# A change to a kernel

A Trainium2 kernel in Tile for eight cores. Each change is traced through the code before it is run; then its result is given, and at the end why.

## The inputs

From the reference program:

~~~python
D_MODEL = 1024
BATCH = 1
SEQ = 256
DEPTH = 2
SSD_HEADS = 16
SSD_HEAD_DIM = 64
SSD_WIDTH = SSD_HEADS * SSD_HEAD_DIM
SSD_GROUPS = 4
SSD_STATE = 128
CONV_K = 4
SSD_CHUNK = 128
CONV_DIM = SSD_WIDTH + 2 * SSD_GROUPS * SSD_STATE
ATT_HEADS = 16
ATT_HEAD_DIM = 64
ATT_WIDTH = ATT_HEADS * ATT_HEAD_DIM
ATT_BRANCHES = ((128, 1), (512, 4), (2048, 16))
BAND_BLOCK = 128
MIX_WIDTH = SSD_WIDTH + ATT_WIDTH
IN_PROJ = SSD_WIDTH + CONV_DIM + SSD_HEADS + 3 * ATT_WIDTH
D_FF = 2816
EPS = 1e-6
kernel_name = "hymba_ssd_dilated_macaron"
_drawn_inputs = setup_float32
def setup_float32(seed: int = 0) -> dict:
    key = jax.random.key(0)
    ks = jax.random.split(key, 24)
    f = jnp.float32
    def normal(k, shape, scale):
        return jax.random.normal(k, shape, f) * scale
    def gain(k, shape):
        return 1.0 + 0.02 * jax.random.normal(k, shape, f)
    dt = jnp.exp(jax.random.uniform(ks[10], (DEPTH, SSD_HEADS), f)
                 * (math.log(0.1) - math.log(0.001)) + math.log(0.001))
    return {
        "x": jax.random.normal(ks[0], (BATCH, SEQ, D_MODEL), f),
        "ffn1_norm": gain(ks[1], (DEPTH, D_MODEL)),
        "ffn1_w_gate": normal(ks[2], (DEPTH, D_MODEL, D_FF), D_MODEL ** -0.5),
        "ffn1_w_up": normal(ks[3], (DEPTH, D_MODEL, D_FF), D_MODEL ** -0.5),
        "ffn1_w_down": normal(ks[4], (DEPTH, D_FF, D_MODEL), D_FF ** -0.5),
        "mix_norm": gain(ks[5], (DEPTH, D_MODEL)),
        "w_in": normal(ks[6], (DEPTH, D_MODEL, IN_PROJ), D_MODEL ** -0.5),
        "conv_w": normal(ks[7], (DEPTH, CONV_K, CONV_DIM), CONV_K ** -0.5),
        "conv_b": normal(ks[8], (DEPTH, CONV_DIM), 0.02),
        "dt_bias": dt + jnp.log(-jnp.expm1(-dt)),
        "a_log": jnp.log(jax.random.uniform(ks[11], (DEPTH, SSD_HEADS), f, 1.0, 16.0)),
        "d_skip": gain(ks[12], (DEPTH, SSD_HEADS)),
        "ssd_norm": gain(ks[13], (DEPTH, SSD_WIDTH)),
        "q_norm": gain(ks[14], (DEPTH, ATT_HEAD_DIM)),
        "k_norm": gain(ks[15], (DEPTH, ATT_HEAD_DIM)),
        "w_out": normal(ks[16], (DEPTH, MIX_WIDTH, D_MODEL), MIX_WIDTH ** -0.5),
        "ffn2_norm": gain(ks[17], (DEPTH, D_MODEL)),
        "ffn2_w_gate": normal(ks[18], (DEPTH, D_MODEL, D_FF), D_MODEL ** -0.5),
        "ffn2_w_up": normal(ks[19], (DEPTH, D_MODEL, D_FF), D_MODEL ** -0.5),
        "ffn2_w_down": normal(ks[20], (DEPTH, D_FF, D_MODEL), D_FF ** -0.5),
    }
def setup_float32(seed=0):
    import zlib
    import numpy as np
    out = dict(_drawn_inputs(seed))
    spreads = {}
    factors = {'ffn1_norm': 3.906,
     'd_skip': 32.189,
     'ssd_norm': 12.201,
     'q_norm': 29.007,
     'k_norm': 28.73,
     'ffn2_norm': 5.934,
     'conv_b': 3.195,
     'a_log': 2.781}
    for name, (base, spread) in spreads.items():
        noise = np.random.default_rng([zlib.crc32(name.encode()), seed]).standard_normal(out[name].shape)
        drawn = base * np.exp(spread * noise) if base else spread * noise
        out[name] = __import__('jax').numpy.asarray(drawn.astype(out[name].dtype))
    for name, factor in factors.items():
        out[name] = (out[name] * factor).astype(out[name].dtype)
    return out
def setup_inputs():
    return {k: jnp.asarray(v).astype(jnp.bfloat16) for k, v in setup_float32(0).items()}
~~~

## The kernel

This version passes the check below.

~~~python
from concourse import mybir
import concourse.bass as bass
F32 = mybir.dt.float32
F16 = mybir.dt.float16
BF16 = mybir.dt.bfloat16
I32 = mybir.dt.int32
A = mybir.AluOpType
AF = mybir.ActivationFunctionType
AX = mybir.AxisListType.X
CORES = ("core_a", "core_b", "hbm")
EPS = 1e-6
LN2, LN3 = 0.6931471805599453, 1.0986122886681098
def input_shard_spec():
    return {
        "ffn1_w_gate": (None, None, CORES),
        "ffn1_w_up": (None, None, CORES),
        "ffn1_w_down": (None, CORES, None),
        "ffn2_w_gate": (None, None, CORES),
        "ffn2_w_up": (None, None, CORES),
        "ffn2_w_down": (None, CORES, None),
    }
def is_ap(x):
    return hasattr(x, "offset") and hasattr(x, "ap") and hasattr(x, "free_size")
def region(ap):
    dims = [(int(s), int(n)) for s, n in ap.ap]
    row = dims[0][0]
    off = int(ap.offset)
    if row <= 0:
        return ap.name, 0, 128, 0, 1 << 30
    scale = mybir.dt.size(ap.dtype)
    p0, f0 = divmod(off, row)
    ext = sum(s * (n - 1) for s, n in dims[1:])
    return ap.name, p0, p0 + dims[0][1], f0 * scale, (f0 + ext + 1) * scale
class Op:
    __slots__ = ("eng", "dur", "lat", "fn", "preds", "succs", "level", "start", "end", "bonus", "n", "at")
class Plan:
    def __init__(self):
        self.ops, self.touch, self.bonus, self.avail = [], {}, 0.0, {}
    def add(self, eng, dur, lat, fn, writes, reads):
        o = Op()
        o.eng, o.dur, o.lat, o.fn, o.bonus, o.n = eng, dur, lat, fn, self.bonus, len(self.ops)
        o.preds, o.succs, o.at = set(), [], 0.0
        for w, group in ((True, writes), (False, reads)):
            for ap in group:
                name, p0, p1, f0, f1 = region(ap)
                if name in self.avail:
                    o.at = max(o.at, self.avail[name])
                hist = self.touch.setdefault(name, [])
                for q, qw, a0, a1, b0, b1 in hist:
                    if q is not o and (w or qw) and a0 < p1 and p0 < a1 and b0 < f1 and f0 < b1:
                        o.preds.add(q)
                if w:
                    hist[:] = [e for e in hist if not (p0 <= e[2] and e[3] <= p1 and f0 <= e[4] and e[5] <= f1
                                                       and e[0] is not o)]
                hist.append((o, w, p0, p1, f0, f1))
        for q in o.preds:
            q.succs.append(o)
        self.ops.append(o)
        return o
    def schedule(self):
        for o in reversed(self.ops):
            o.level = o.dur + o.lat + max((s.level for s in o.succs), default=0.0)
        left = {o: len(o.preds) for o in self.ops}
        ready = {}
        free = {}
        for o in self.ops:
            if not left[o]:
                ready.setdefault(o.eng, []).append((o.at, o))
        order = []
        n = len(self.ops)
        while len(order) < n:
            best = None
            for e, lst in ready.items():
                if not lst:
                    continue
                f = free.get(e, 10.3)
                lo = min(max(f, r) for r, _ in lst)
                r, o = max(((r, o) for r, o in lst if max(f, r) <= lo + 0.12), key=lambda ro: (ro[1].level + ro[1].bonus, -ro[1].n))
                st = max(f, r)
                if best is None or st < best[0]:
                    best = (st, r, o, e)
            st, r, o, e = best
            ready[e].remove((r, o))
            o.start, o.end = st, st + o.dur
            free[e] = o.end
            order.append(o)
            for s in o.succs:
                left[s] -= 1
                if not left[s]:
                    t = max(max(q.end + (0.0 if q.eng == s.eng == "PE" else q.lat) for q in s.preds), s.at)
                    ready.setdefault(s.eng, []).append((t, s))
        order.sort(key=lambda o: (o.start, o.n))
        return order
class K:
    def __init__(self, tc, ins, outs):
        self.tc, self.nc, self.ins, self.outs = tc, tc.nc, ins, outs
        self.plan = Plan()
        self.tiles = {}
    def pe(self, *mms):
        nc = self.nc
        dur, writes, reads = 0.0, [], []
        for o, a, b, st, sp in mms:
            c = max(b.free_size(), 128) / 1950.0
            dur += c * 4 if b.dtype == F32 else c
            writes.append(o)
            reads += [a, b]
        def fn():
            for o, a, b, st, sp in mms:
                nc.tensor.matmul(o, a, b, start=st, stop=sp)
        self.plan.add("PE", dur, 0.2, fn, writes, reads)
    def rec(self, eng, method, args, kw):
        h = self.nc.vector if eng == "DVE" else self.nc.scalar
        writes, reads, n = [], [], 0
        for i, x in list(enumerate(args)) + list(kw.items()):
            if is_ap(x):
                (writes if i in (0, "out", "accum_out") else reads).append(x)
                n = max(n, x.free_size())
        if eng == "DVE":
            dur = 0.07 + 0.00104 * n
        else:
            dur = 0.095 + 0.00083 * n + (0.09 if "accum_out" in kw or is_ap(kw.get("bias")) else 0.0)
        self.plan.add(eng, dur, 0.14, lambda: getattr(h, method)(*args, **kw), writes, reads)
    def tt(self, out, in0, in1, op):
        self.rec("DVE", "tensor_tensor", (), dict(out=out, in0=in0, in1=in1, op=op))
    def ts(self, out, in0, s1, op0, s2=None, op1=None):
        kw = dict(out=out, in0=in0, scalar1=s1, scalar2=s2, op0=op0)
        if op1 is not None:
            kw["op1"] = op1
        self.rec("DVE", "tensor_scalar", (), kw)
    def stt(self, out, in0, scalar, in1, op0, op1):
        self.rec("DVE", "scalar_tensor_tensor", (), dict(out=out, in0=in0, scalar=scalar, in1=in1, op0=op0, op1=op1))
    def vcopy(self, out, in_):
        self.rec("DVE", "tensor_copy", (), dict(out=out, in_=in_))
    def red(self, out, in_, op, **kw):
        self.rec("DVE", "tensor_reduce", (), dict(out=out, in_=in_, axis=AX, op=op, **kw))
    def act(self, out, in_, func, **kw):
        self.rec("ACT", "activation", (out, in_, func), kw)
    def scopy(self, out, in_):
        self.rec("ACT", "copy", (out, in_), {})
    def send(self, dst, src, after, **kw):
        n = 0.2 if src.free_size() == 1 else 0.8
        def fn():
            s = self.cc.sems[self.nsem]
            self.nsem += 1
            inc = self.cc.remote_dma_broadcast_einops(dst, src, remote_sem=s, **kw)
            self.cc.wait_inc(s, inc, acquire=[after])
        self.plan.add("X", n, 0.95, fn, [after], [src])
    def st(self, name, shape, dt):
        if name not in self.tiles:
            self.tiles[name] = self.const.tile(shape, dt, name=name)
        return self.tiles[name]
    def wk(self, h, name, shape, dt):
        return self.st(f"{name}_h{h}", shape, dt)
    def rsqrt(self, h, x, scale, shape, tag):
        t = self.wk(h, tag + "t", shape, F32)
        self.act(t[:], x, AF.Ln, bias=self.eps[:], scale=float(scale))
        self.act(t[:], t[:], AF.Exp, scale=-0.5)
        return t
    def sigmoid(self, e, x, n):
        self.act(e, x, AF.Exp, scale=-1.0)
        self.act(e, e, AF.Ln, bias=self.one[0:n])
        self.act(e, e, AF.Exp, scale=-1.0)
    def loads(self):
        nc, ins, cp = self.nc, self.ins, self.const
        pid = nc.sync.partition_id()
        grp = nc.sync.snap(pid // 2)
        q = nc.sync
        clock = [9.9]
        hist = []
        limit = [3.0]
        def ld(out, in_, us, gate=True, late=False):
            if late:
                def fn():
                    q.dma_start(out=out, in_=in_)
                clock[0] += us
                o = self.plan.add("SP", 0.0, us + 2.0, fn, [out], [])
                o.at = max(o.at, clock[0] - us)
                return
            i, tot = len(hist), us
            while i and tot + hist[i - 1][1] <= limit[0]:
                i -= 1
                tot += hist[i][1]
            if gate and i:
                q.value_load(hist[i - 1][0])
            q.dma_start(out=out, in_=in_)
            clock[0] += us
            self.plan.avail[out.name] = clock[0] + 0.9
            if gate:
                hist.append(((out if len(out.shape) == 2 else out[:, 0])[0:1, 0:2].bitcast(I32), us))
        x = ins["x"]
        self.xin = []
        for h in range(2):
            t = cp.tile([128, 1024], BF16, name=f"xin{h}")
            ld(t[:], x[0, h * 128:(h + 1) * 128, :], 0.8, False)
            self.xin.append(t)
        self.nw = cp.tile([128, 3, 2, 8], BF16, name="nw")
        for i, n in enumerate(("ffn1_norm", "mix_norm", "ffn2_norm")):
            nc.scalar.dma_start(out=self.nw[:, i], in_=ins[n].rearrange("l (p k) -> p l k", k=8))
        self.plan.avail[self.nw.name] = 13.0
        self.wg, self.wu, self.wd, self.wm, self.wo = {}, {}, {}, {}, {}
        def ffn_w(key, l, f, late=False):
            if key == (1, 1):
                g, u, d = self.wg[0, 0], self.wu[0, 0], self.wd[0, 0]
            else:
                g = [cp.tile([128, 4, 352], BF16, name=f"wg{key}{a}") for a in range(2)]
                u = [cp.tile([128, 4, 352], BF16, name=f"wu{key}{a}") for a in range(2)]
                d = [cp.tile([128, 1024], BF16, name=f"wd{key}{a}") for a in range(3)]
            gs = ins[f + "_w_gate"][l].rearrange("(p k) n -> p k n", k=8)
            us = ins[f + "_w_up"][l].rearrange("(p k) n -> p k n", k=8)
            ds_ = ins[f + "_w_down"][l]
            for t, s in ((g, gs), (u, us)):
                for a in range(2):
                    ld(t[a][:], s[:, a * 4:a * 4 + 4], 1.1, late=late)
            for a, n in enumerate((128, 128, 96)):
                ld(d[a][0:n], ds_[a * 128:a * 128 + n], 0.75, late=late)
            self.wg[key], self.wu[key], self.wd[key] = g, u, d
        def mix_w(l):
            src = ins["w_in"][l].rearrange("(p k) n -> p k n", k=8)
            w = {}
            t = cp.tile([128, 8, 386], BF16, name=f"wqkv{l}")
            ld(t[:, :, 384:386], src[:, :, bass.ds(pid * 2 + 3072, 2)], 0.45, False)
            for j, o in enumerate((3088, 4112, 5136)):
                ld(t[:, :, j * 128:(j + 1) * 128], src[:, :, bass.ds(pid * 128 + o, 128)], 1.46)
            w["qkv"] = t
            for n, (o, r) in (("B", (2048, grp)), ("C", (2560, grp)), ("xs", (1024, pid))):
                t = cp.tile([128, 8, 128], BF16, name=f"w{n}{l}")
                ld(t[:], src[:, :, bass.ds(r * 128 + o, 128)], 1.46)
                w[n] = t
            t = cp.tile([128, 8, 128], BF16, name=f"wz{l}")
            ld(t[:], src[:, :, bass.ds(pid * 128, 128)], 1.46)
            w["z"] = t
            o = [cp.tile([128, 1024], BF16, name=f"wo{l}{a}") for a in range(2)]
            for a in (1, 0):
                ld(o[a][:], ins["w_out"][l, bass.ds(pid * 128 + 1024 * a, 128), :], 0.75)
            self.wm[l], self.wo[l] = w, o
        def small():
            g = nc.gpsimd
            pg = g.partition_id()
            gg = g.snap(pg // 2)
            self.cw = cp.tile([8, 3, 128], BF16, name="cw")
            self.cbi = cp.tile([2, 3, 128], BF16, name="cbi")
            self.nr = cp.tile([2, 3, 128], BF16, name="nr")
            self.sr = cp.tile([1, 3, 2, 2], BF16, name="sr")
            w4 = ins["conv_w"].rearrange("l k (s x) -> (l k) s x", s=4)
            b4 = ins["conv_b"].rearrange("l (s x) -> l s x", s=4)
            def sml(out, in_):
                g.dma_start(out=out, in_=in_)
                clock2[0] += 0.6
                self.plan.avail[out.name] = clock2[0]
            clock2 = [16.0]
            self.xo = cp.tile([16, 2, 1024], BF16, name="xo")
            sml(self.xo[:], x[0].rearrange("(h r) d -> r h d", h=2)[bass.ds(pg * 16, 16)])
            sml(self.cw[:, 0:2], w4[:, 2:4, bass.ds(gg * 128, 128)])
            sml(self.cw[:, 2], ins["conv_w"].rearrange("l k c -> (l k) c")[:, bass.ds(pg * 128, 128)])
            for i, n in enumerate(("dt_bias", "a_log", "d_skip")):
                sml(self.sr[:, i], ins[n][:, bass.ds(pg * 2, 2)].unsqueeze(0))
            sml(self.cbi[:, 0:2], b4[:, 2:4, bass.ds(gg * 128, 128)])
            sml(self.cbi[:, 2], ins["conv_b"][:, bass.ds(pg * 128, 128)])
            for i, n in enumerate(("q_norm", "k_norm")):
                sml(self.nr[:, i].rearrange("l (a e) -> l a e", a=2), ins[n][:, :].unsqueeze(1).to_broadcast([2, 2, 64]))
            sml(self.nr[:, 2], ins["ssd_norm"][:, bass.ds(pg * 128, 128)])
        ffn_w((0, 0), 0, "ffn1")
        self.small = small
        mix_w(0)
        limit[0] = 2.3
        ffn_w((0, 1), 0, "ffn2")
        ffn_w((1, 0), 1, "ffn1")
        mix_w(1)
        self.late = lambda: ffn_w((1, 1), 1, "ffn2", True)
    def consts(self):
        nc, cp = self.nc, self.const
        G = nc.gpsimd
        dist = cp.tile([128, 256], I32, name="dist")
        rows = cp.tile([128, 128], I32, name="rows")
        cols = cp.tile([128, 128], I32, name="cols")
        self.wrm = cp.tile([128, 128], BF16, name="wrm")
        self.eps = cp.tile([128, 1], F32, name="epst")
        self.one = cp.tile([128, 1], F32, name="onet")
        G.memset(self.eps[:], EPS)
        G.memset(self.one[:], 1.0)
        G.iota(dist[:], pattern=[[-1, 256]], base=128, channel_multiplier=1)
        G.memset(self.wrm[:], 1.0)
        self.small()
        G.iota(rows[:], pattern=[[0, 128]], base=0, channel_multiplier=1)
        G.iota(cols[:], pattern=[[1, 128]], base=0, channel_multiplier=0)
        self.onesD = cp.tile([128, 128], BF16, name="onesD")
        self.ones = cp.tile([128, 128], BF16, name="ones")
        G.memset(self.onesD[:], 1.0 / 1024)
        G.memset(self.ones[:], 1.0)
        self.qz, self.Xz, self.Stz, self.cbuf, self.kbuf, self.vbuf = [], [], [], [], [], []
        for i in range(2):
            self.cbuf.append(cp.tile([128, 3, 259], F16, name=f"cbuf{i}"))
            self.kbuf.append(cp.tile([128, 256], F16, name=f"kbuf{i}"))
            self.vbuf.append(cp.tile([128, 2, 384], F16, name=f"vbuf{i}"))
            self.qz.append(cp.tile([128, 2, 128], F16, name=f"qz{i}"))
            self.Xz.append(cp.tile([128, 384], F16, name=f"Xz{i}"))
            self.Stz.append(cp.tile([128, 384], F16, name=f"Stz{i}"))
            G.memset(self.cbuf[i][:, :, 0:3], 0.0)
            for t in (self.vbuf, self.qz, self.Xz, self.Stz):
                G.memset(t[i][:], 0.0)
        dg = dist[:, 128:256]
        self.idf = cp.tile([128, 128], F32, name="idf")
        self.idh = cp.tile([128, 128], F16, name="idh")
        self.idb = cp.tile([128, 128], BF16, name="idb")
        self.id1k = cp.tile([128, 128], F16, name="id1k")
        self.triu = cp.tile([128, 128], F32, name="triu")
        self.ts(self.idh[:], dg, 0.0, A.is_equal)
        self.vcopy(self.idb[:], self.idh[:])
        self.vcopy(self.idf[:], self.idh[:])
        self.ts(self.triu[:], dg, 0.0, A.is_le)
        self.ts(self.id1k[:], self.idh[:], 1024.0, A.mult)
        m = cp.tile([128, 256], I32, name="cm")
        m2 = cp.tile([128, 256], I32, name="cm2")
        m4 = cp.tile([128, 256], F32, name="cm4")
        m16 = cp.tile([128, 256], F32, name="cm16")
        c = cp.tile([128, 256], F32, name="cc")
        ts, tt = self.ts, self.tt
        ts(m[:], dist[:], 15, A.bitwise_and)
        ts(m16[:], m[:], 0.0, A.is_equal)
        self.sel = []
        for s in (0.5, 1.0):
            t = cp.tile([128, 16], F16, name=f"sel{len(self.sel)}")
            ts(t[:], m16[:, 128:144], s, A.mult)
            self.sel.append(t)
        self.pair = cp.tile([128, 128], F32, name="pair")
        tt(rows[:], rows[:], cols[:], A.bitwise_xor)
        ts(rows[:], rows[:], 111, A.bitwise_and)
        ts(self.pair[:], rows[:], 0.0, A.is_equal)
        ts(m2[:], dist[:], 3, A.bitwise_and)
        ts(m4[:], m2[:], 0.0, A.is_equal)
        tt(c[:], m4[:], m16[:], A.add)
        ts(m4[:], dist[:], 128.0, A.is_le)
        tt(c[:], c[:], m4[:], A.add)
        ts(m4[:], dist[:], 0.0, A.is_ge)
        tt(c[:], c[:], m4[:], A.mult)
        ts(m4[:], c[:], 2.0, A.is_equal, LN2 / 1024, A.mult)
        ts(m16[:], c[:], 3.0, A.is_equal, LN3 / 1024, A.mult)
        tt(m4[:], m4[:], m16[:], A.add)
        ts(m16[:], c[:], 0.0, A.is_equal, -65504.0, A.mult)
        self.amask = cp.tile([128, 256], F16, name="amask")
        tt(self.amask[:], m4[:], m16[:], A.add)
        self.nwf = cp.tile([128, 3, 2, 8], F32, name="nwf")
        self.vcopy(self.nwf[:], self.nw[:])
    def vec_setup(self):
        cp = self.const
        b = self.bank[1][1][:, 384:512]
        vt = cp.tile([128, 36], F32, name="vt")
        self.pe(*[(b[:, j * 8:j * 8 + 8], self.cw[:, j], self.idb[0:8, 0:8], True, True) for j in range(3)])
        self.pe(*[(b[:, 24 + 2 * j:26 + 2 * j], self.cbi[:, j], self.idb[0:2, 0:2], True, True) for j in range(3)],
                *[(b[:, 30 + 2 * j:32 + 2 * j], self.nr[:, j], self.idb[0:2, 0:2], True, True) for j in range(3)])
        self.vcopy(vt[:], b[:, 0:36])
        sm = cp.tile([128, 3, 2, 2], F32, name="sm")
        self.pe((b[:, 64:76], self.ones[0:1, :], self.sr[:].rearrange("o a b c -> o (a b c)"), True, True))
        self.vcopy(sm[:].rearrange("p a b c -> p (a b c)"), b[:, 64:76])
        self.vt, self.dgw, self.dgd, self.qkn, self.dtb, self.aneg = vt, {}, {}, {}, {}, {}
        def diag(out, col, i):
            if i % 2:
                self.act(out, self.idb[:], AF.Copy, scale=col)
            else:
                self.ts(out, self.idb[:], col, A.mult)
        for l in range(2):
            t = [cp.tile([128, 4, 128], BF16, name=f"dgw{l}{j}") for j in range(3)]
            for j in range(3):
                for k in range(4):
                    r = j * 8 + l * 4 + k
                    diag(t[j][:, k], vt[:, r:r + 1], k)
            self.dgw[l] = t
            dc = cp.tile([128, 1], F32, name=f"dc{l}")
            for a in range(2):
                self.vcopy(dc[a * 64:(a + 1) * 64], sm[a * 64:(a + 1) * 64, 2, l, a:a + 1])
            d = cp.tile([128, 128], BF16, name=f"dgd{l}")
            diag(d[:], dc[:], 0)
            self.dgd[l] = d
            q = cp.tile([128, 1], F32, name=f"qkn{l}")
            self.stt(q[:], vt[:, 30 + l:31 + l], 0.125, vt[:, 32 + l:33 + l], A.mult, A.mult)
            self.qkn[l] = q
            self.dtb[l] = sm[:, 0, l]
            a = cp.tile([128, 2], F32, name=f"an{l}")
            self.act(a[:], sm[:, 1, l], AF.Exp)
            self.ts(a[:], a[:], -1.0, A.mult)
            self.aneg[l] = a
        self.xres = []
        for h in range(2):
            p = b
            self.pe(*[(p[:, k * 16:(k + 1) * 16], self.xo[:, h, k::8], self.idb[0:16, 0:16], True, True) for k in range(8)])
            t = cp.tile([128, 128], F32, name=f"xres{h}")
            self.vcopy(t[:], p)
            self.xres.append(t)
    def first_norm(self, h):
        x = self.xin[h]
        sq = self.wk(h, "part", [128, 1024], F16)
        ss = self.wk(h, "fss", [128, 1], F32)
        self.act(sq[:], x[:], AF.Square, accum_out=ss[:])
        r = self.rsqrt(h, ss[:], 1.0 / 1024, [128, 1], "fr")
        dr = self.wk(h, "fdr", [128, 128], F16)
        self.ts(dr[:], self.idh[:], r[:], A.mult)
        H = self.hbuf[1][h]
        for b in range(2):
            p = self.bank[h][b]
            self.pe(*[(p[:, k * 128:(k + 1) * 128], x[:, b * 4 + k::8], dr[:], True, True) for k in range(4)])
            for kk in range(4):
                k = b * 4 + kk
                o, s, w = H[:, k * 128:(k + 1) * 128], p[:, kk * 128:(kk + 1) * 128], self.nwf[:, 0, 0, k:k + 1]
                if b:
                    self.act(o, s, AF.Copy, scale=w)
                else:
                    self.ts(o, s, w, A.mult)
        return lambda k: H[:, k * 128:(k + 1) * 128]
    def ffn(self, key, h, Hk):
        wg, wu, wd = self.wg[key], self.wu[key], self.wd[key]
        a = self.wk(h, "ffa", [128, 3, 128], F16)
        ms = [128, 128, 96]
        pg, pu, p0, p1 = self.bank[h]
        sil = self.wk(h, "sA", [128, 384], F32)
        gc = self.wk(h, "sB", [128, 384], F32)
        ex = self.wk(h, "sC", [128, 384], F32)
        def proj(p, w, mt):
            m = ms[mt]
            self.pe(*[(p[0:m, mt * 128:mt * 128 + 128], w[k // 4][:, k % 4, mt * 128:mt * 128 + m], Hk(k),
                       k == 0, k == 7) for k in range(8)])
        for mt in range(3):
            proj(pg, wg, mt)
        for mt in range(3):
            proj(pu, wu, mt)
        for lo, hi in ((0, 2), (2, 3)):
            m = ms[hi - 1]
            c = slice(lo * 128, hi * 128)
            self.ts(gc[0:m, c], pg[0:m, c], -40.0, A.max)
            self.sigmoid(ex[0:m, c], gc[0:m, c], m)
            self.tt(sil[0:m, c], ex[0:m, c], gc[0:m, c], A.mult)
            self.tt(a[0:m, lo:hi].rearrange("p a b -> p (a b)"), sil[0:m, c], pu[0:m, c], A.mult)
        for mt in range(3):
            m = ms[mt]
            for n, p in enumerate((p0, p1)):
                self.pe((p[:], a[0:m, mt], wd[mt][0:m, n * 512:(n + 1) * 512], mt == 0, mt == 2))
        part = self.wk(h, "part", [128, 1024], F16)
        self.evac(part, (p0, p1))
        return part
    def evac(self, part, pp):
        self.scopy(part[:, 0:512], pp[0][:])
        self.vcopy(part[:, 512:1024], pp[1][:])
    def mixer(self, l, h, H):
        wm, wo = self.wm[l], self.wo[l]
        Hk = lambda k: H[:, k::8]
        b0, b1, b2, b3 = self.bank[h]
        wk = lambda n, s, d: self.wk(h, n, s, d)
        small = [128, 2]
        pt = b1
        self.pe(*[(pt[:, 0:386], Hk(k), wm["qkv"][:, k], k == 0, k == 7) for k in range(8)])
        x, na, e, dt, adt = (wk(n, small, F32) for n in ("dx", "dna", "de", "ddt", "dadt"))
        self.tt(x[:], pt[:, 384:386], self.dtb[l], A.add)
        self.stt(na[:], x[:], -1.0, x[:], A.mult, A.min)
        self.act(e[:], na[:], AF.Exp)
        self.act(e[:], e[:], AF.Ln, bias=self.one[:])
        self.stt(dt[:], x[:], 0.0, e[:], A.max, A.add)
        self.tt(adt[:], dt[:], self.aneg[l][:], A.mult)
        cb = self.cbuf[l]
        vc, ex = wk("sB", [128, 384], F32), wk("sC", [128, 384], F32)
        sil = wk("csil", [128, 384], F16)
        for j, n in enumerate(("B", "C", "xs")):
            c = slice(j * 128, (j + 1) * 128)
            self.pe(*[(b0[:, c], wm[n][:, k], Hk(k), k == 0, k == 7) for k in range(8)])
            self.scopy(cb[:, j, 3 + h * 128:3 + (h + 1) * 128], b0[:, c])
            self.pe(*[(b2[:, c], self.dgw[l][j][:, k], cb[:, j, h * 128 + k:h * 128 + k + 128], k == 0, k == 3) for k in range(4)])
            self.ts(vc[:, c], b2[:, c], self.vt[:, 24 + 2 * j + l:25 + 2 * j + l], A.add, -40.0, A.max)
            if j:
                c = slice(0, 256) if j == 1 else c
                self.sigmoid(ex[:, c], vc[:, c], 128)
                self.tt(sil[:, c], ex[:, c], vc[:, c], A.mult)
        BT, CT, xsT = (sil[:, j * 128:(j + 1) * 128] for j in range(3))
        pz = b2[:, 384:512]
        self.pe(*[(pz, wm["z"][:, k], Hk(k), k == 0, k == 7) for k in range(8)])
        zc, ze, sz, szn = (wk(n, [128, 128], F32) for n in ("zc", "ze", "sz", "szn"))
        self.ts(zc[:], pz, -40.0, A.max)
        self.sigmoid(ze[:], zc[:], 128)
        self.tt(sz[:], ze[:], zc[:], A.mult)
        self.ts(szn[:], sz[:], self.vt[:, 34 + l:35 + l], A.mult)
        pac = b3[:, 0:256]
        self.pe((b0[:, 388:390], self.triu[:], adt[:], True, True))
        for a in range(2):
            self.pe((pac[:, a * 128:(a + 1) * 128], adt[:, a:a + 1].to_broadcast([128, 128]), self.triu[:], True, True))
        acs = wk("acs", small, F32)
        self.vcopy(acs[:], b0[:, 388:390])
        seg = wk("seg", [128, 2, 128], F32)
        for a in range(2):
            self.ts(seg[:, a], pac[:, a * 128:(a + 1) * 128], acs[:, a:a + 1], A.subtract, 0.0, A.min)
        dec, decm = wk("dec", [128, 2, 128], F16), wk("decm", [128, 2, 128], F16)
        self.act(dec[:], seg[:], AF.Exp)
        self.tt(decm[:], dec[:], self.triu[:].unsqueeze(1).to_broadcast([128, 2, 128]), A.mult)
        qsq, ss4, qh = wk("qsq", [128, 4, 64], F32), wk("ss4", [128, 4], F32), wk("qh", [128, 4, 64], F16)
        self.act(qsq[:].rearrange("p a e -> p (a e)"), pt[:, 0:256], AF.Square)
        self.red(ss4[:], qsq[:], A.add)
        r4 = self.rsqrt(h, ss4[:], 1.0 / 64, [128, 4], "r4")
        self.tt(qh[:], pt[:, 0:256].rearrange("p (a e) -> p a e", a=4), r4[:].unsqueeze(2).to_broadcast([128, 4, 64]), A.mult)
        pq = b3[:, 256:512]
        for a in range(2):
            self.pe((pq[:, a * 128:(a + 1) * 128], qh[:, 2 * a:2 * a + 2].rearrange("p a e -> p (a e)"), self.idh[:], True, True))
        qz, kT, vb = self.qz[h], self.kbuf[l], self.vbuf[l]
        for a in range(2):
            s = slice(a * 64, (a + 1) * 64)
            self.ts(qz[s, a], pq[s, 0:128], self.qkn[l][s], A.mult)
        self.scopy(kT[:, h * 128:(h + 1) * 128], pq[:, 128:256])
        self.scopy(vb[:, h].rearrange("p (a x) -> p a x", a=2)[:, :, 0:64], pt[:, 256:384].rearrange("p (a e) -> p a e", a=2))
        nb = h + 1
        nk = 128 * nb
        P, dr = wk("P", [128, 2, 256], F16), wk("dr", [128, 2, 128], F16)
        nm, den, rd = (wk(n, small, F32) for n in ("nm", "den", "rd"))
        for a in range(2):
            o = b0[:, a * nk:(a + 1) * nk]
            self.pe((o, self.id1k[:], self.amask[:, 256 - nk:256], True, False), (o, qz[:, a], kT[:, 0:nk], False, True))
        self.red(nm[:], b0[:, 0:2 * nk].rearrange("p (a k) -> p a k", a=2), A.max, negate=True)
        for a in range(2):
            self.act(P[:, a, 0:nk], b0[:, a * nk:(a + 1) * nk], AF.Exp, bias=nm[:, a:a + 1], accum_out=den[:, a:a + 1])
        self.rec("DVE", "reciprocal", (rd[:], den[:]), {})
        for a in range(2):
            self.ts(dr[:, a], self.idh[:], rd[:, a:a + 1], A.mult)
        pb = b2
        X = self.Xz[h]
        xv = lambda t: t[:].rearrange("p (a x) -> p a x", a=2)[:, :, 0:64]
        self.pe((pb[:, 0:128], BT, CT, True, True))
        M = wk("M", [128, 2, 128], F16)
        self.tt(M[:], decm[:], pb[:, 0:128].unsqueeze(1).to_broadcast([128, 2, 128]), A.mult)
        self.pe((pb[:, 128:256], xsT, self.idh[:], True, True))
        self.tt(xv(X), pb[:, 128:256].rearrange("p (a e) -> p a e", a=2), dt[:].unsqueeze(2).to_broadcast([128, 2, 64]), A.mult)
        py = b3[:, 0:128]
        if h == 1:
            ec, C2 = wk("ec", [128, 2, 128], F16), wk("C2", [128, 2, 128], F16)
            self.act(ec[:], pac.rearrange("p (a t) -> p a t", a=2), AF.Exp)
            self.tt(C2[:], ec[:], CT.unsqueeze(1).to_broadcast([128, 2, 128]), A.mult)
        seq = [(self.dgd[l][:], xsT)]
        if h == 1:
            seq += [(self.Stz[l][:, a * 128:(a + 1) * 128], C2[:, a]) for a in range(2)]
        seq += [(X[:, a * 128:(a + 1) * 128], M[:, a]) for a in range(2)]
        self.pe(*[(py, u, v, i == 0, i == len(seq) - 1) for i, (u, v) in enumerate(seq)])
        ys, yz, ysq = wk("ys", [128, 128], F16), wk("yz", [128, 128], F32), wk("ysq", [128, 128], BF16)
        self.tt(ys[:], py, szn[:], A.mult)
        self.tt(yz[:], py, sz[:], A.mult)
        self.act(ysq[:], yz[:], AF.Square)
        pss, ssy = b2[:, 256:257], wk("ssy", [128, 1], F32)
        self.pe((pss, ysq[:], self.ones[:, 0:1], True, True))
        self.vcopy(ssy[:], pss)
        self.send(self.rQ[h][:], ssy[:], self.rQ[h][:], rearrange="R (S t) d -> S (R t) d")
        if h == 0:
            self.pe((pb[:, 256:384], BT, self.idh[:], True, True))
            Bt, Xd = wk("Bt", [128, 128], F16), wk("Xd", [128, 2, 64], F16)
            self.scopy(Bt[:], pb[:, 256:384])
            self.tt(Xd[:], xv(X), decm[:, :, 127:128].to_broadcast([128, 2, 64]), A.mult)
            self.pe((pb[:, 384:512], Bt[:], Xd[:].rearrange("p a e -> p (a e)"), True, True))
            self.scopy(xv(self.Stz[l]), pb[:, 384:512].rearrange("p (a e) -> p a e", a=2))
        n2 = nb * 128
        PT = wk("PT", [128, 512], F16)
        for a in range(2):
            self.pe(*[(b0[:, a * n2 + b * 128:a * n2 + (b + 1) * 128], P[:, a, b * 128:(b + 1) * 128], dr[:, a], True, True)
                      for b in range(nb)])
        self.scopy(PT[:, 0:n2], b0[:, 0:n2])
        self.vcopy(PT[:, n2:2 * n2], b0[:, n2:2 * n2])
        pya = b3[:, 128:256]
        seq = [(a, b) for a in range(2) for b in range(nb)]
        self.pe(*[(pya, vb[:, b, a * 128:(a + 1) * 128], PT[:, (a * nb + b) * 128:(a * nb + b + 1) * 128],
                   i == 0, i == len(seq) - 1) for i, (a, b) in enumerate(seq)])
        ya = wk("ya", [128, 128], F16)
        self.scopy(ya[:], pya)
        parta, part = wk("part", [128, 1024], F16), wk("parts", [128, 1024], F16)
        for src, w, pp, out in ((ya, wo[1], (b0, b1), parta), (ys, wo[0], (b2, b3), part)):
            for n in range(2):
                self.pe((pp[n][:], src[:], w[:, n * 512:(n + 1) * 512], True, True))
            if src is ya:
                self.evac(out, pp)
                self.send(self.rA[h][:], parta[:], self.rA[h][:], rearrange="R (S t) d -> S (R t) d")
            else:
                self.evac(out, pp)
        self.send(self.rS[h][:], part[:], self.rS[h][:], rearrange="R (S t) d -> S (R t) d")
    def reduce_norm(self, s, h):
        b0, b1, b2, b3 = self.bank[h]
        l, w = divmod(s + 1, 3)
        p = b0[:, 0:128]
        wk = lambda n, s, d: self.wk(h, n, s, d)
        if s % 3 == 1:
            rA, rS = self.rA[h], self.rS[h]
            self.pe(*[(p[:, k * 16:(k + 1) * 16], rA[:, k:1024:8], self.sel[1][:], True, True) for k in range(8)])
            xr0 = self.xres[h]
            self.tt(xr0[:], xr0[:], p, A.add)
            self.pe((b1[:, 0:1], self.pair[:], self.rQ[h][:], True, True))
            ry = self.rsqrt(h, b1[:, 0:1], 1.0 / 256, [128, 1], "ry")
            sy = wk("sy", [128, 16], F16)
            self.ts(sy[:], self.sel[1][:], ry[:], A.mult)
            p = b1[:, 128:256]
            self.pe(*[(p[:, k * 16:(k + 1) * 16], rS[:, k:1024:8], sy[:], True, True) for k in range(8)])
        else:
            r = self.rbuf[s % 2][h]
            self.pe(*[(p[:, k * 16:(k + 1) * 16], r[:, k::8], self.sel[0][:], True, True) for k in range(8)])
        xr = self.xres[h]
        self.tt(xr[:], xr[:], p, A.add)
        sq = wk("nsq", [128, 128], BF16)
        self.act(sq[:], xr[:], AF.Square)
        xw = wk("nxw", [128, 8, 16], F32)
        self.tt(xw[:], xr[:].rearrange("p (k t) -> p k t", k=8), self.nwf[:, w, l, :].unsqueeze(2).to_broadcast([128, 8, 16]), A.mult)
        pm, ms = b1[:, 0:128], wk("nms", [128, 16], F32)
        self.pe((pm, self.onesD[:], sq[:], True, True))
        self.red(ms[:], pm.rearrange("p (k t) -> p t k", k=8), A.add)
        rr = self.rsqrt(h, ms[:], 1.0, [128, 16], "nr")
        hh = wk("nh", [128, 128], F16)
        hv = hh[:].rearrange("p (t k) -> p k t", k=8) if w == 1 else hh[:].rearrange("p (k t) -> p k t", k=8)
        self.tt(hv, xw[:], rr[:].unsqueeze(1).to_broadcast([128, 8, 16]), A.mult)
        H = self.hbuf[s % 2][h]
        self.send(H[:].rearrange("p (r f) -> p r f", r=8), hh[:], H[:], repeat="R p f -> S p R f")
        if w == 1:
            return H
        Hv = H[:].rearrange("p (r k t) -> p r k t", r=8, k=8)
        return lambda k: Hv[:, :, k, :]
    def final(self, h):
        b0, b1, b2, b3 = self.bank[h]
        xt = self.wm[h]["qkv"][0:16].rearrange("p a b -> p (a b)").bitcast(F32)[:, 0:1024]
        for n, p in enumerate((b0, b1)):
            self.pe(*[(p[0:16, kk * 128:(kk + 1) * 128], self.xres[h][:, (n * 4 + kk) * 16:(n * 4 + kk + 1) * 16], self.idf[:],
                       True, True) for kk in range(4)])
            self.vcopy(xt.rearrange("t (p k) -> t k p", k=8)[:, n * 4:(n + 1) * 4, :],
                       p[0:16, :].rearrange("t (k p) -> t k p", k=4))
        r = self.rbuf[1][h]
        y = self.wo[0][h][0:16]
        for n, p in enumerate((b2, b3)):
            c = slice(n * 512, (n + 1) * 512)
            self.pe((p[0:16, :], self.sel[0][:], r[:, c], True, True))
            self.tt(y[:, c], p[0:16, :], xt[:, c], A.add)
        f = self.fbuf[h]
        self.send(f[:], y, f[:], repeat="R t d -> S (R t) d")
        out = self.outs[0][0, h * 128:(h + 1) * 128, :]
        self.plan.add("SP", 0.1, 2.0, lambda: self.nc.sync.dma_start(out=out, in_=f[:]), [], [f[:]])
    def stage(self, s, h, Hk):
        self.plan.bonus = 5.0 if h == 0 else 0.0
        l, w = divmod(s, 3)
        if w == 1:
            self.mixer(l, h, Hk)
        else:
            part = self.ffn((l, w // 2), h, Hk)
            r = self.rbuf[s % 2][h]
            self.send(r[:], part[:], r[:], rearrange="R (S t) d -> S (R t) d")
        return self.reduce_norm(s, h) if s < 5 else self.final(h)
    def issue(self, order):
        nc = self.nc
        last = None
        spare = self.bank[0][0][:, 392:512]
        for _ in range(60):
            nc.tensor.matmul(spare, self.wrm[:], self.wrm[:, 0:120], start=True, stop=True)
        for o in order:
            if o.eng == "PE":
                if last is not None and o.start - last > 1.5:
                    for _ in range(int((o.start - last - 0.8) / 0.07)):
                        nc.tensor.matmul(spare, self.wrm[:], self.wrm[:, 0:120], start=True, stop=True)
                last = o.end
            o.fn()
    def run(self):
        tc, nc = self.tc, self.nc
        with tc.sbuf_pool(name="const", bufs=1) as self.const, tc.psum_pool(name="psum", bufs=1) as psum:
            cp = self.const
            self.bank = [[psum.tile([128, 512], F32, name=f"bank{h}{i}") for i in range(4)] for h in range(2)]
            t2 = lambda n, w, dt: [cp.tile([128, w], dt, name=f"{n}{h}") for h in range(2)]
            self.rbuf = [t2("rb0", 1024, F16), t2("rb1", 1024, F16)]
            self.hbuf = [t2("hb0", 1024, F16), t2("hb1", 1024, F16)]
            self.rA, self.rS, self.fbuf = t2("ra", 1024, F16), t2("rs", 1024, F16), t2("fb", 1024, BF16)
            self.rQ = t2("rq", 1, F32)
            E = mybir.EngineType
            with tc.manual_schedule(engines={E.SP, E.Activation, E.Pool}):
                self.loads()
                nc.scalar.preload_act_table_set("natural_log_exp_and_others")
                self.consts()
            shared = [t[:] for g in (self.rbuf + self.hbuf + [self.rA, self.rS, self.rQ, self.fbuf]) for t in g]
            with tc.collective(replica_groups=[list(range(8))], shared_outs=shared, sems=32) as self.cc:
                self.nsem = 0
                Hs = [self.first_norm(h) for h in range(2)]
                self.vec_setup()
                for s in range(6):
                    if s == 1:
                        self.late()
                    for h in range(2):
                        Hs[h] = self.stage(s, h, Hs[h])
                order = self.plan.schedule()
                for o in order:
                    if o.eng == "X":
                        print("planned send %.2f" % o.start)
                print("planned end", max(o.end for o in order), {e: sum(o.dur for o in order if o.eng == e) for e in ("PE", "ACT", "DVE", "X")})
                with tc.manual_schedule(engines={E.PE, E.Activation, E.DVE}):
                    self.issue(order)
def kernel(tc, ins, outs):
    K(tc, ins, outs).run()
~~~

## The check

Each version is built for the chip and then run in the instruction-level simulator with its race detector on. The run must end, and the outputs must be finite and agree with the reference within bounds. A version can fail by a data race, a semaphore race, a deadlock, NaN or inf, wrong values, a read of memory that it has not written, or a refusal by the build. The simulator fills memory that was never written with NaN and refuses most reads of bytes that still belong to an earlier tile. Tile gives a tile its slot at its first write; tiles of one tag take their slots in the order in which the code first writes them, while other ready work may be reordered; a deadlock over slots is found when the kernel is built. The race detector takes semaphore waits and drains, with what follows from them, as order. Queue order serves between TensorE's matmuls and transposes, except in the row-tile case below; on another engine it does not order a compute instruction's write after an earlier compute instruction's read, whatever the distance. It also counts as data races, when nothing orders them, two engines on one PSUM bank and 32-partition quadrant, reads included; two matmuls from different row tiles of one tiling mode into one bank and quadrant; and two Pool instructions in which different Q7 cores both read or both write the same 16 partitions, the cores being counted from each operand's start partition. A wait on an engine's compute instruction covers its earlier compute instructions. Most reads of SBUF or PSUM bytes last written under another tensor's name are refused, padding included.

## Change 1, to the kernel above

~~~diff
--- before.py
+++ after.py
@@ -1,3 +1,4 @@
+import random
 from concourse import mybir
 import concourse.bass as bass
 F32 = mybir.dt.float32
@@ -32,17 +33,19 @@
     ext = sum(s * (n - 1) for s, n in dims[1:])
     return ap.name, p0, p0 + dims[0][1], f0 * scale, (f0 + ext + 1) * scale
 class Op:
-    __slots__ = ("eng", "dur", "lat", "fn", "preds", "succs", "level", "start", "end", "bonus", "n", "at")
+    __slots__ = ("eng", "dur", "lat", "fn", "preds", "succs", "level", "start", "end", "key", "pri", "n", "at", "spare")
 class Plan:
     def __init__(self):
-        self.ops, self.touch, self.bonus, self.avail = [], {}, 0.0, {}
+        self.ops, self.touch, self.key, self.avail = [], {}, 0, {}
     def add(self, eng, dur, lat, fn, writes, reads):
         o = Op()
-        o.eng, o.dur, o.lat, o.fn, o.bonus, o.n = eng, dur, lat, fn, self.bonus, len(self.ops)
-        o.preds, o.succs, o.at = set(), [], 0.0
+        o.eng, o.dur, o.lat, o.fn, o.key, o.n = eng, dur, lat, fn, self.key, len(self.ops)
+        o.preds, o.succs, o.at, o.spare = set(), [], 0.0, ""
         for w, group in ((True, writes), (False, reads)):
             for ap in group:
                 name, p0, p1, f0, f1 = region(ap)
+                if name == self.spare and f1 > 392 * 4:
+                    o.spare = "w" if w else "r"
                 if name in self.avail:
                     o.at = max(o.at, self.avail[name])
                 hist = self.touch.setdefault(name, [])
@@ -57,31 +60,51 @@
             q.succs.append(o)
         self.ops.append(o)
         return o
-    def schedule(self):
+    def finish(self):
         for o in reversed(self.ops):
             o.level = o.dur + o.lat + max((s.level for s in o.succs), default=0.0)
-        left = {o: len(o.preds) for o in self.ops}
-        ready = {}
-        free = {}
+        rng = random.Random(1)
+        keys = sorted({o.key for o in self.ops})
+        best = {k: 6.0 if k % 2 == 0 else 0.0 for k in keys}
+        span, order = self.schedule(best)
+        for i in range(400):
+            trial = dict(best)
+            for k in rng.sample(keys, rng.choice((1, 1, 2, 3))):
+                trial[k] += rng.gauss(0.0, 4.0)
+            s, o = self.schedule(trial)
+            if s <= span:
+                best, span, order = trial, s, o
+        return order
+    def schedule(self, bonus):
+        left, ready, free, start, order = {}, {}, {}, {}, []
         for o in self.ops:
+            o.pri = o.level + bonus[o.key]
+            left[o] = len(o.preds)
             if not left[o]:
                 ready.setdefault(o.eng, []).append((o.at, o))
-        order = []
         n = len(self.ops)
+        pick = {}
         while len(order) < n:
             best = None
             for e, lst in ready.items():
                 if not lst:
                     continue
-                f = free.get(e, 10.3)
-                lo = min(max(f, r) for r, _ in lst)
-                r, o = max(((r, o) for r, o in lst if max(f, r) <= lo + 0.12), key=lambda ro: (ro[1].level + ro[1].bonus, -ro[1].n))
-                st = max(f, r)
-                if best is None or st < best[0]:
-                    best = (st, r, o, e)
+                c = pick.get(e)
+                if c is None:
+                    f = free.get(e, 10.3)
+                    lo = max(f, min(r for r, _ in lst)) + 0.12
+                    c = None
+                    for ro in lst:
+                        if ro[0] <= lo and (c is None or ro[1].pri > c[1].pri):
+                            c = ro
+                    c = pick[e] = (max(f, c[0]), c[0], c[1], e)
+                if best is None or c[0] < best[0]:
+                    best = c
             st, r, o, e = best
             ready[e].remove((r, o))
+            pick[e] = None
             o.start, o.end = st, st + o.dur
+            start[o] = st
             free[e] = o.end
             order.append(o)
             for s in o.succs:
@@ -89,8 +112,9 @@
                 if not left[s]:
                     t = max(max(q.end + (0.0 if q.eng == s.eng == "PE" else q.lat) for q in s.preds), s.at)
                     ready.setdefault(s.eng, []).append((t, s))
-        order.sort(key=lambda o: (o.start, o.n))
-        return order
+                    pick[s.eng] = None
+        span = max(o.end for o in order)
+        return span, sorted(((start[o], o) for o in order), key=lambda x: (x[0], x[1].n))
 class K:
     def __init__(self, tc, ins, outs):
         self.tc, self.nc, self.ins, self.outs = tc, tc.nc, ins, outs
@@ -101,7 +125,7 @@
         dur, writes, reads = 0.0, [], []
         for o, a, b, st, sp in mms:
             c = max(b.free_size(), 128) / 1950.0
-            dur += c * 4 if b.dtype == F32 else c
+            dur += c * 3.5 if b.dtype == F32 else c
             writes.append(o)
             reads += [a, b]
         def fn():
@@ -116,7 +140,7 @@
                 (writes if i in (0, "out", "accum_out") else reads).append(x)
                 n = max(n, x.free_size())
         if eng == "DVE":
-            dur = 0.07 + 0.00104 * n
+            dur = 0.07 + 0.00104 * n + (0.06 if any(is_ap(kw.get(k)) and n > 64 for k in ("scalar1", "scalar2")) else 0.0)
         else:
             dur = 0.095 + 0.00083 * n + (0.09 if "accum_out" in kw or is_ap(kw.get("bias")) else 0.0)
         self.plan.add(eng, dur, 0.14, lambda: getattr(h, method)(*args, **kw), writes, reads)
@@ -168,6 +192,7 @@
         clock = [9.9]
         hist = []
         limit = [3.0]
+        slow = [1.08]
         def ld(out, in_, us, gate=True, late=False):
             if late:
                 def fn():
@@ -183,7 +208,7 @@
             if gate and i:
                 q.value_load(hist[i - 1][0])
             q.dma_start(out=out, in_=in_)
-            clock[0] += us
+            clock[0] += us * slow[0]
             self.plan.avail[out.name] = clock[0] + 0.9
             if gate:
                 hist.append(((out if len(out.shape) == 2 else out[:, 0])[0:1, 0:2].bitcast(I32), us))
@@ -263,6 +288,7 @@
         self.small = small
         mix_w(0)
         limit[0] = 2.3
+        slow[0] = 1.25
         ffn_w((0, 1), 0, "ffn2")
         ffn_w((1, 0), 1, "ffn1")
         mix_w(1)
@@ -536,13 +562,13 @@
         self.tt(ys[:], py, szn[:], A.mult)
         self.tt(yz[:], py, sz[:], A.mult)
         self.act(ysq[:], yz[:], AF.Square)
-        pss, ssy = b2[:, 256:257], wk("ssy", [128, 1], F32)
+        pss, ssy = b1[:, 400:401], wk("ssy", [128, 1], F32)
         self.pe((pss, ysq[:], self.ones[:, 0:1], True, True))
         self.vcopy(ssy[:], pss)
         self.send(self.rQ[h][:], ssy[:], self.rQ[h][:], rearrange="R (S t) d -> S (R t) d")
         if h == 0:
+            Bt, Xd = wk("Bt", [128, 128], F16), wk("Xd", [128, 2, 64], F16)
             self.pe((pb[:, 256:384], BT, self.idh[:], True, True))
-            Bt, Xd = wk("Bt", [128, 128], F16), wk("Xd", [128, 2, 64], F16)
             self.scopy(Bt[:], pb[:, 256:384])
             self.tt(Xd[:], xv(X), decm[:, :, 127:128].to_broadcast([128, 2, 64]), A.mult)
             self.pe((pb[:, 384:512], Bt[:], Xd[:].rearrange("p a e -> p (a e)"), True, True))
@@ -627,7 +653,7 @@
         out = self.outs[0][0, h * 128:(h + 1) * 128, :]
         self.plan.add("SP", 0.1, 2.0, lambda: self.nc.sync.dma_start(out=out, in_=f[:]), [], [f[:]])
     def stage(self, s, h, Hk):
-        self.plan.bonus = 5.0 if h == 0 else 0.0
+        self.plan.key = 2 * s + h + 2
         l, w = divmod(s, 3)
         if w == 1:
             self.mixer(l, h, Hk)
@@ -638,22 +664,26 @@
         return self.reduce_norm(s, h) if s < 5 else self.final(h)
     def issue(self, order):
         nc = self.nc
-        last = None
+        last, live = None, set()
         spare = self.bank[0][0][:, 392:512]
         for _ in range(60):
             nc.tensor.matmul(spare, self.wrm[:], self.wrm[:, 0:120], start=True, stop=True)
-        for o in order:
+        for t, o in order:
             if o.eng == "PE":
-                if last is not None and o.start - last > 1.5:
-                    for _ in range(int((o.start - last - 0.8) / 0.07)):
+                if last is not None and not live:
+                    for _ in range(int((t - last - 0.2) / 0.08)):
                         nc.tensor.matmul(spare, self.wrm[:], self.wrm[:, 0:120], start=True, stop=True)
-                last = o.end
+                last = t + o.dur
+                if o.spare == "w":
+                    live |= {q for q in o.succs if q.spare == "r"}
+            live.discard(o)
             o.fn()
     def run(self):
         tc, nc = self.tc, self.nc
         with tc.sbuf_pool(name="const", bufs=1) as self.const, tc.psum_pool(name="psum", bufs=1) as psum:
             cp = self.const
             self.bank = [[psum.tile([128, 512], F32, name=f"bank{h}{i}") for i in range(4)] for h in range(2)]
+            self.plan.spare = self.bank[0][0][:].name
             t2 = lambda n, w, dt: [cp.tile([128, w], dt, name=f"{n}{h}") for h in range(2)]
             self.rbuf = [t2("rb0", 1024, F16), t2("rb1", 1024, F16)]
             self.hbuf = [t2("hb0", 1024, F16), t2("hb1", 1024, F16)]
@@ -674,11 +704,9 @@
                         self.late()
                     for h in range(2):
                         Hs[h] = self.stage(s, h, Hs[h])
-                order = self.plan.schedule()
-                for o in order:
-                    if o.eng == "X":
-                        print("planned send %.2f" % o.start)
-                print("planned end", max(o.end for o in order), {e: sum(o.dur for o in order if o.eng == e) for e in ("PE", "ACT", "DVE", "X")})
+                order = self.plan.finish()
+                print("planned end", max(t + o.dur for t, o in order), {e: sum(o.dur for _, o in order if o.eng == e) for e in ("PE", "ACT", "DVE", "X")})
+                print("planned X", [round(t, 1) for t, o in order if o.eng == "X"])
                 with tc.manual_schedule(engines={E.PE, E.Activation, E.DVE}):
                     self.issue(order)
 def kernel(tc, ins, outs):
~~~

### Trace

1. Hunks in order.
   - `import random`, and the `Op` slots: `bonus` becomes `key`, `pri`, `spare`.
   - `Plan.add`: marks an op "w" or "r" if it touches `self.spare` past byte 392*4 = 1568.
   - `schedule` splits into `finish` (401 trial orders, seed 1) and `schedule(bonus)`, which returns (start, op) pairs and caches `pick`.
   - Cost constants change: F32 matmul 3.5, DVE +0.06, load clock `slow` 1.08 then 1.25.
   - `pss` moves from `b2[:, 256:257]` to `b1[:, 400:401]`.
   - The `wk` line for `Bt, Xd` moves above one matmul.
   - `stage` sets `key`.
   - `issue`: fillers on bank00 columns 392:512 for shorter gaps, guarded by `live`.
   - `run` sets `plan.spare` and prints differently.

2. Is the Python sound? `self.spare` is assigned in `run` right after `bank`, before `consts()` makes the first `add`. `o.pri` and `o.spare` are slots, and no use of `bonus` as an attribute is left. Keys are 0 (first_norm, vec_setup) and 2..13, so there are 13 keys and `rng.sample(keys, 3)` is legal. In `schedule` the local `best` hides nothing that is needed there. `c[1].pri` reads the op of a (r, o) pair, and the later 4-tuple puts r at index 1, o at 2, e at 3, matching `st, r, o, e = best`.

3. Can the cached `pick` be stale? It depends on `free[e]` and `ready[e]`. Both change when e is picked (`pick[e] = None`) or when a successor becomes ready (`pick[s.eng] = None`). An initial fill precedes all picks. Nothing stale remains.

4. Is each trial order topological after sorting by (start, n)? A successor becomes ready only when all preds are placed, at t >= q.end, plus latency unless both are PE. PE ops have positive duration; the late SP ops have duration 0 but latency `us + 2.0`. So every pred starts strictly earlier. `start` is a fresh dict per trial, so the kept order keeps its own times although `o.start` is overwritten; `issue` uses t. Every trial has the same dependency set.

5. Do all cores get one send order? `random.Random(1)` is fixed. Iterating `o.preds`, a set, only appends o once to each q.succs, so succs are ordered by op number. The levels are maxima. The order is deterministic. Sends per half: four FFN stages 1 each = 4, two mixers 3 each = 6, five norms = 5, final 1: 16, so 32 in two halves against `sems=32`. Each semaphore is used once.

6. Could a new order let a remote write reach a buffer still being read elsewhere? `rbuf[0][h]` is used at s = 0, 2, 4. A peer's s=2 send needs its `hbuf[1]` from s=1, hence every core's s=1 broadcast, which lies after that core's s=0 reads of `rbuf[0][h]`. `hbuf[1]`: first_norm writes it locally, ffn s=0 reads it, and the remote write at s=1 needs that core's `rA`/`rS` contributions, computed from its s=0 result. `hbuf[0]`, read in the mixer, is next written at s=2, past those sends. `rA`, `rS`, `rQ` are read before `hh`, and rewritten at s=4. These chains are data dependences within one h, so trial bonuses cannot break them.

7. Could a blocking wait on sends form a cycle? Send k's source depends on earlier sends only, in the same order on each core. Whatever queue `wait_inc` occupies, a wait for k needs only every core's send k. No cycle follows.

8. New `pss`. `b1` in the mixer holds `pt[:, 0:386]`; column 400 is outside it. Its start=True matmul clears has_written for the bank; the Trainium skill's PSUM page says only bits are cleared, not data. The `pt` group is one `pe` call whose 8 matmuls are contiguous, so no accumulation is open. Readers of `pt` (ACT square, `qh`, `vb` copy) see unchanged bytes; bank-level ordering between engines comes from Tile, in issue order. The full-bank `wo[1]` write to b1 overlaps column 400, so `add` makes it wait for `vcopy(ssy[:], pss)`. For h=1, vec_setup used bank[1][1] columns 384:512; its reads are in `touch` as well. One fp32 column from a bf16 product is legal.

9. Removed order: `pb[:, 256:384]` no longer follows the `pss` read. Its other overlaps in b2 (conv j=2, columns 256:384, read by `vc`) are tracked and are upstream of BT/`xsT` use. Moving `wk("Bt")` changes no first write.

10. Fillers. Could one wipe live data in bank00 columns 392:512? The writers reaching there for h=0: first_norm's b=0 block kk=3; `wo[1]` full `b0`; final's `p[0:16, ...]` block kk=3. Scores and PT use nk=128, so they end at 256. ffn `pg` ends at 384; `acs` ends at 390, byte 1560, below 1568. Each such writer is one `pe` op marked "w".
   The readers (the scaled copy kk=3, `scopy(part[:, 0:512])`, final's `vcopy` of `p[0:16, :]`) have f1 = 2048 and are "r", and they are succs through `hist`. When the writer is issued, `live` gains them; each leaves only when issued itself. A filler traced after the reader gets the write-after-read wait.

11. Does a filler damage partial sums? Multi-op accumulation exists only in ffn's `(p0, p1)`, banks 2 and 3, never bank00. Every bank00 group is contiguous within one `fn`. Fillers come between ops, so cleared bits hit finished groups. Data in columns below 392 stays. `range(int(negative))` is empty.

12. Could fillers deadlock? Each waits only for bank00 accesses traced earlier; PE, ACT and DVE keep trace order, so waits point backwards. `wrm` is memset before.

13. Load clock: `slow` only moves `avail` and `o.at`; `value_load` gating still uses `us`. `late` DMAs rewrite wg/wu/wd[0,0] after tracked reads of those tile names. Trial orders place them after those readers.

14. Local reuse: "part", `xt` in wm[h]["qkv"], and `y` in wo[0][h] keep their tile name under bitcast, and `region` scales by dtype size, so their hazards stay in the plan.

15. Weighing: no fault was followed to failure. The riskiest new access is the more frequent filler into bank00 beside full-bank results; `if last is not None and not live:` with `live |= {q for q in o.succs if q.spare == "r"}` closes it. The `pss` move is closed by the overlap test in `add`. The forecast is that the version passes; the remaining doubt lies in the new issue order.

Verdict before the run: it passes the check (chance of passing: 90 in 100).

### Result

The version passed the check.

## Why change 1 passed

A near version produced NaN or inf:

~~~text
concourse.bass_interp.WorkerFailure: Worker process crashed during simulation: 1 (exit code 1), 2 (exit code 1), 3 (exit code 1), 4 (exit code 1), 5 (exit code 1), 6 (exit code 1), 7 (exit code 1), 8 (exit code 1)
Worker 1 raised bass_rust.NonfiniteError: the PE array's copy of I-717's weights has 360 nonfinite elements, 2.197265625%
(The other workers' errors are in this exception's `raised`, and on stderr.)
~~~

From that version to this one:

~~~diff
--- before.py
+++ after.py
@@ -34,5 +34,5 @@
     return ap.name, p0, p0 + dims[0][1], f0 * scale, (f0 + ext + 1) * scale
 class Op:
-    __slots__ = ("eng", "dur", "lat", "fn", "preds", "succs", "level", "start", "end", "key", "pri", "n", "at")
+    __slots__ = ("eng", "dur", "lat", "fn", "preds", "succs", "level", "start", "end", "key", "pri", "n", "at", "spare")
 class Plan:
     def __init__(self):
@@ -41,8 +41,10 @@
         o = Op()
         o.eng, o.dur, o.lat, o.fn, o.key, o.n = eng, dur, lat, fn, self.key, len(self.ops)
-        o.preds, o.succs, o.at = set(), [], 0.0
+        o.preds, o.succs, o.at, o.spare = set(), [], 0.0, ""
         for w, group in ((True, writes), (False, reads)):
             for ap in group:
                 name, p0, p1, f0, f1 = region(ap)
+                if name == self.spare and f1 > 392 * 4:
+                    o.spare = "w" if w else "r"
                 if name in self.avail:
                     o.at = max(o.at, self.avail[name])
@@ -663,5 +665,5 @@
     def issue(self, order):
         nc = self.nc
-        last = None
+        last, live = None, set()
         spare = self.bank[0][0][:, 392:512]
         for _ in range(60):
@@ -669,8 +671,11 @@
         for t, o in order:
             if o.eng == "PE":
-                if last is not None:
+                if last is not None and not live:
                     for _ in range(int((t - last - 0.2) / 0.08)):
                         nc.tensor.matmul(spare, self.wrm[:], self.wrm[:, 0:120], start=True, stop=True)
                 last = t + o.dur
+                if o.spare == "w":
+                    live |= {q for q in o.succs if q.spare == "r"}
+            live.discard(o)
             o.fn()
     def run(self):
@@ -679,4 +684,5 @@
             cp = self.const
             self.bank = [[psum.tile([128, 512], F32, name=f"bank{h}{i}") for i in range(4)] for h in range(2)]
+            self.plan.spare = self.bank[0][0][:].name
             t2 = lambda n, w, dt: [cp.tile([128, w], dt, name=f"{n}{h}") for h in range(2)]
             self.rbuf = [t2("rb0", 1024, F16), t2("rb1", 1024, F16)]
~~~

The place most exposed is bank00, columns 392:512, which `issue` overwrites with filler matmuls of ones. A filler is traced just before a PE op, so results whose reader is not yet traced are replaced by 128 (128 products of 1). The version holds because of `if last is not None and not live:`: `live |= {q for q in o.succs if q.spare == "r"}` adds a writer's unissued readers, and `live.discard(o)` drops each only when it is issued. `add` marks them by `f1 > 392 * 4`, with the bank named in `self.plan.spare`.

The near version lacks these lines and fills any planned gap of at least 0.28. Likely victim (the message names no pair): first_norm's block kk=3 of bank00, where 120 tokens become 128. Gate and up then depend almost wholly on that constant, and a product above 65504 becomes inf in F16 `ffa`. The message's 360 elements, 2.197% of 128×128, fit 3 hidden rows × 120 tokens.

It was no race: Tile orders the reader after the filler, which gives the wrong bytes. The rule is in the code. The first passing kernel had no such guard; only its threshold `> 1.5` left readers time to be traced first.

The trace in hindsight. The forecast was right. Step 10 decided it: it asks whether fillers wipe live columns of bank00, names the full-bank writers and readers with f1 = 2048, and closes on `live`. Step 6 is false in "`rbuf[0][h]` is used at s = 0, 2, 4": s = 4 is a mixer (4 % 3 = 1), so the buffer is used at s = 0 and 2, and `rbuf[1]` at 3 and 5. The ordering argument there stands. Step 9's "upstream of BT/xsT use" holds for `xsT` alone, since conv j=2 does not feed `BT`; what orders the write of `pb[:, 256:384]` after `vc`'s read is the overlap that `add` tracks, so its conclusion stands. Step 7 left open which queue `wait_inc` holds; by default it executes nothing, and later uses of the acquired buffer wait. The sends count, 16 per half and 32 in all, recounts. The pass settles the doubt about the new issue order for the simulator only; a chip run is not run.

To carry over. When filler matmuls write a fixed PSUM region and the change lets them run in shorter gaps, check that every result written there has all its readers issued before the next filler is traced; tile dependencies order the accesses but do not preserve the data.
